# A change to a kernel

A Trainium2 kernel in raw Bass. Each change is traced through the code before it is run; then its result is given, and at the end why.

## The inputs

From the reference program:

~~~python
D_MODEL = 2048
BATCH = 1
SEQ = 256
DEPTH = 1
DEC_BATCH = 8
DEC_SEQ = 8
PAST_LEN = 1024
PAGE_SIZE = 128
ATT_HEADS = 8
HEAD_DIM = 128
ATT_W = ATT_HEADS * HEAD_DIM
SSM_W = D_MODEL - ATT_W
SSM_GROUP = 16
SSM_GROUPS = SSM_W // SSM_GROUP
SSM_STATE = 64
D_FF = 5632
CONV_W = 3
Q_BLOCK = 128
N_MOD = 6
IN_COLS = 3 * ATT_W + SSM_W + 2 * D_MODEL
DN_ALPHA = (2.0 * DEPTH) ** 0.25
DN_BETA = (8.0 * DEPTH) ** -0.25
LN_EPS = 1e-5
SB_BIAS_LO = -7.0
SB_BIAS_HI = -5.0
kernel_name = 'stick_breaking_s5_hybrid_step'
~~~

The reference program's inputs, by name, type and shape:

~~~text
x_prompt: float32 [1, 256, 2048]
x_sample: float32 [8, 8, 2048]
cache_k: float32 [1, 80, 128, 8, 128]
cache_v: float32 [1, 80, 128, 8, 128]
state_ssm_re: float32 [1, 8, 64, 64]
state_ssm_im: float32 [1, 8, 64, 64]
state_conv: float32 [1, 8, 2, 11264]
page_table: int32 [8, 8]
c_prompt: float32 [1, 2048]
c_sample: float32 [8, 2048]
w_ada: float32 [1, 2048, 12288]
b_ada: float32 [1, 12288]
w_in: float32 [1, 2048, 8192]
w_att_br: float32 [1, 1024, 2048]
w_ssm_br: float32 [1, 1024, 2048]
w_out: float32 [1, 2048, 2048]
sb_bias: float32 [1, 8]
ssm_a_re: float32 [1, 64, 64]
ssm_a_im: float32 [1, 64, 64]
ssm_log_dt: float32 [1, 64]
ssm_b_re: float32 [1, 64, 64, 16]
ssm_b_im: float32 [1, 64, 64, 16]
ssm_c_re: float32 [1, 64, 16, 64]
ssm_c_im: float32 [1, 64, 16, 64]
ssm_d: float32 [1, 1024]
w_glu: float32 [1, 1024, 1024]
b_glu: float32 [1, 1024]
ln1_g: float32 [1, 2048]
ln1_b: float32 [1, 2048]
w_up: float32 [1, 2048, 11264]
conv_w: float32 [1, 3, 11264]
conv_b: float32 [1, 11264]
w_down: float32 [1, 5632, 2048]
ln2_g: float32 [1, 2048]
ln2_b: float32 [1, 2048]
~~~

## The kernel

This version passes the check below. Parts that the changes do not touch are left out, as marked.

~~~python
import math
import concourse.bass as bass
from concourse import mybir
P = 128
F32 = mybir.dt.float32
F32R = mybir.dt.float32r
I32 = mybir.dt.int32
ALU = mybir.AluOpType
ACT = mybir.ActivationFunctionType
ds = bass.ds
D = 2048
NP = 256
SB, ST = 8, 8
T = NP + SB * ST
# ... lines 15 to 17 left out
GROUPS, GC, GS = 64, 16, 64
FF = 5632
PAGE, PAGES = 128, 8
KD = D // P
KA = AW // P
JF = FF // P
MODS = 6
NC = 1 + SB
CHUNK = 8
CP = NP // CHUNK
CT = CP + SB
GB = P // GC
# ... lines 30 to 34 left out
QUARTERS = [12, 12, 10, 10]
# ... lines 36 to 42 left out
class Own:
# ... lines 44 to 47 left out
    def end(self, passes):
        assert self.k == self.per_pass, (self.k, self.per_pass)
        self.count, self.index = self.count + passes * self.per_pass, None
    def mark(self, instruction):
        instruction.then_inc(self.sem, 1)
        if self.index is None:
            self.count += 1
        else:
            self.k += 1
# ... lines 57 to 59 left out
    def step(self, instruction):
        self.mark(instruction)
        self.settle()
def hybrid_step(nc, x_prompt, x_sample, cache_k, cache_v, state_ssm_re, state_ssm_im, state_conv, page_table,
# ... lines 64 to 66 left out
                y_prompt, y_sample, k_prompt, v_prompt, ssm_re_prompt, ssm_im_prompt, conv_prompt,
                k_sample, v_sample, ssm_re_sample, ssm_im_sample, conv_sample):
    n_phys = cache_k.shape[1]
    S = {}
    def sem(name):
        S[name] = nc.alloc_semaphore(name)
# ... lines 73 to 76 left out
    CH = T * 4
# ... lines 78 to 85 left out
    mod = at("mod", [P, MODS * KD, NC], small)
    par = at("par", [P, 256], small + 3456)
# ... lines 88 to 99 left out
    xT = at("xT", [P, KD, T], r_x)
    hH, hL = (at(n, [P, KD, T], r_h + i * KD * CH, F32R) for i, n in enumerate(("hH", "hL")))
# ... lines 102 to 108 left out
    crows = at("crows", [NC, D], r_h + 24576)
    csil = at("csil", [NC, D], r_h + 32768)
# ... lines 111 to 121 left out
    cT = at("cT", [P, KD, NC], r_tail2 + 4352 + 5120)
    cHL = at("cHL", [P, KD, 2 * NC], r_small2, F32R)
    ada_rows = at("ada_rows", [2 * NC, BLOCK], r_small2 + 1152)
    add_up = at("add_up", [2 * NC, NC], r_small2 + 3200)
# ... lines 126 to 145 left out
    kh = at("kh", [P, NP], r_small2 + 4096)
# ... lines 147 to 168 left out
    fin = at("fin", [GROUPS, NC, P], r_small2)
# ... lines 170 to 179 left out
    mu, var, sd, rstd, newton = (at(n, [P, T], r_u + (KD + i) * CH) for i, n in enumerate(("mu", "var", "sd", "rstd", "newton")))
    res = [at(f"res{i}", [P, T], r_u + (KD + 5 + i) * CH) for i in range(2)]
    conv_raw = at("conv_raw", [2 * JF, SB * 2, P], r_u + (KD + 7) * CH)
    conv_st = at("conv_st", [P, SB * 2, 2 * JF], r_small2)
    fH, fL = (at(n, [P, QUARTERS[0], T], r_u + i * QUARTERS[0] * CH, F32R) for i, n in enumerate(("fH", "fL")))
    yacc = at("yacc", [P, KD, T], r_u + 24 * CH)
# ... lines 186 to 189 left out
    rows_out = at("rows_out", [P, NC * 2, 2 * JF], r_f + 6 * EB + CH)
    rows_t = at("rows_t", [2 * JF, NC * 2, P], r_h)
    ytok = at("ytok", [P, 3, D], r_ring)
# ... lines 193 to 198 left out
    for name in ("c_landed x_landed params_landed ssm_landed pages_landed silu_ready ident_ready consts_ready "
                 "flipped flips_read ada_copied ada_turned ada_mod prep_act prep_dve v_ready w_flipped w_read "
                 "w1_stored taps_stored p_stored zeros_stored p_ready mod_ready h_ready hi_done split_done chunk_done half_hi half_split half_done own_act "
                 "own_dve own_pool ytk_turned proj_ready u_stored v_stored k_stored vtok_read "
                 "head_staged pz_done state_step bias_landed carried p_exp_in p_ln p_s p_cs p_arg p_w p_pv att_p q_staged z_copied zn_copied z_turned pv_rows o_act o_dve vnew_landed "
                 "k_flipped kt_dve kt_act scored s_z s_e_in s_ln s_s s_r s_cs s_arg s_w s_pv att_s zn_done "
# ... lines 205 to 211 stand in the diff
    uraw_landed, w1_landed, kt_landed, pt_landed, y_stored = ([sem(f"{n}{i}") for i in range(2)] for n in (
        "uraw_landed", "w1_landed", "kt_landed", "pt_landed", "y_stored"))
    kpage_landed = [sem(f"kpage_landed{i}") for i in range(KSLOTS)]
    vpage_landed = [sem(f"vpage_landed{i}") for i in range(PAGES)]
    acc_free = [sem(f"acc_free{i}") for i in range(2)]
# ... lines 217 to 220 left out
    MERGE, OUT = GLU + KA, GLU + KA + 4 * KD
    FFN = OUT + KD
    stages = [("glu", GLU, KA // 4, [KA] * 4), ("merge", MERGE, KD, [KD, KA, KD, KA]),
              ("out", OUT, KD // 4, [KD] * 4)]
    def nth_pair(n):
        return (n - (GLU - 4 * KA)) // 2
# ... lines 227 to 229 left out
    n0, j0 = FFN, 0
    for q, nj in enumerate(QUARTERS):
        stages.append((f"up{q}", n0, nj // 2, [KD] * 4))
        stages.append((f"down{q}", n0 + 2 * nj, KD // 4, [nj] * 4))
        n0, j0 = n0 + 2 * nj + KD, j0 + nj
# ... lines 235 to 256 left out
    def passes(eng, stage, own, per_pass, body):
        n = passes_of[stage]
        with eng.Fori(0, n - 1) as i:
            if own:
                own.begin(i, per_pass)
            body(i, ks_of[stage])
            if own:
                own.end(n - 1)
        body(n - 1, ks_of[next_of[stage]] if stage in next_of else None)
    def samples(ap):
        return ap[:, NP:T].rearrange("p (b t) -> p b t", b=SB)
    def late(t):
        return t[:, NP + 2:EXT].rearrange("p (b t) -> p b t", b=SB)[:, :, 0:ST]
    def per_sample(ap):
        return ap.unsqueeze(2).to_broadcast([P, SB, ST])
    def setup_turns():
        yield [(csil[0:NC, k * P:(k + 1) * P], NC) for k in range(KD)], P, cT[:].rearrange("p k c -> p (k c)")
        yield [(pr[:, i, :], P) for i in range(2)], P, par[:]
        yield [(prw[:, i, :], 2 * JF) for i in range(3)] + [(prd[:], KA)], P, cw[:]
        yield [(a_raw[:, i, :], GROUPS) for i in range(2)], P, small64[:, 0:2, :]
        for dst, v in ((b1, 0), (b2, 1)):
            for half in range(2):
                src = b_raw[:].rearrange("g v (p n) -> g (v p) n", n=GC)
                yield ([(src[:, v * GS:v * GS + P, 8 * half + n], GROUPS) for n in range(8)], P,
                       dst[:].rearrange("p g n -> p n g")[:, 8 * half:8 * half + 8, :])
        for dst, v in ((c1, 0), (c2, 1)):
            for half in range(2):
                src = c_raw[:].rearrange("g n v p -> g n (v p)")
                yield ([(src[:, 8 * half + n, v * GS:v * GS + P], GROUPS) for n in range(8)], P,
                       dst[:].rearrange("p g n -> p n g")[:, 8 * half:8 * half + 8, :])
        for k in range(KD):
            yield ([(xrows[0:min(P, T - t * P), t, k * P:(k + 1) * P], min(P, T - t * P)) for t in range(3)], P, xT[:, k, :])
# ... lines 289 to 307 left out
    def rows_out_turns():
        for first in range(0, NC * 2, 4):
            n = min(4, NC * 2 - first)
            yield [(rows_out[:, first + r, :], P) for r in range(n)], 2 * JF, rows_t[:, first:first + n, :]
    def y_turns():
        for quarter in range(4):
            for t in range(3):
                rows = min(P, T - t * P)
                yield ([(xT[:, 4 * quarter + c, t * P:t * P + rows], P) for c in range(4)], rows,
                       ytok[0:rows, t, quarter * 512:(quarter + 1) * 512])
    def width(sources):
        return sum(w for _, w in sources)
    rows_copied = []
    block = nc.Block()
    with block:
        @block.sync
        def _(sp):
            sp.dma_start(crows[0:1, :], c_prompt).then_inc(S["c_landed"], 16)
            sp.dma_start(crows[1:NC, :], c_sample).then_inc(S["c_landed"], 16)
            def load(n, s, K, src):
                sp.wait_ge(S["split_done"], n + 1)
                alone(sp)
                sp.dma_start(ring[s][:, 0:K, :], src).then_inc(ring_landed[s], 16)
# ... lines 331 to 417 left out
            yt = y_tok[0:NP].rearrange("(t p) d -> p t d", p=P)
            sp.dma_start(ytk[:, 0:2, :], yt).then_inc(S["ytk_landed"], 16)
            sp.dma_start(ytk[0:SB * ST, 2, :], y_tok[NP:T]).then_inc(S["ytk_landed"], 16)
# ... lines 421 to 433 left out
            sp.dma_start(conv_raw[:], state_conv[0].rearrange("b i (r c) -> r (b i) c", c=P)).then_inc(S["conv_landed"], 16)
            j0 = 0
            for q, nj in enumerate(QUARTERS):
                n0 = first_of[f"up{q}"]
                with sp.Fori(0, nj // 2) as i:
                    for cc in range(4):
                        column = (j0 + cc // 2) * P + (cc % 2) * FF
                        load(i * 4 + (n0 + cc), cc, KD, w_up_d[:, :, ds(i * (2 * P) + column, P)])
                n0 = first_of[f"down{q}"]
                with sp.Fori(0, KD // 4) as i:
                    for cc in range(4):
                        load(i * 4 + (n0 + cc), cc, nj, w_down_d[:, j0:j0 + nj, ds((i * 4 + cc) * P, P)])
                j0 += nj
            sp.wait_ge(S["flips_read"], 60)
# ... lines 448 to 458 stand in the diff
            pool.sem_inc(S["ug_ready"], 2)
            own = Own(pool, S["own_pool"])
            own.mark(g.memset(zeros[:], 0.0))
            own.mark(g.memset(ident[:], 0.0))
# ... lines 463 to 480 left out
            g.tensor_scalar(sign[:, 1:2], sign[:, 0:1], -1.0, None, ALU.mult).then_inc(S["consts_ready"], 1)
            pool.dma_start(taps_d[P:P + 112], zeros[:]).then_inc(S["zeros_stored"], 16)
            pool.wait_ge(S["prep_dve"], 1)
            def out_of_state(i, first=False):
# ... lines 485 to 491 left out
                own.mark(g.tensor_tensor(blocks(PT), power(pows[0]), rows(c1), ALU.mult))
                own.step(g.tensor_tensor(blocks(PX), power(pows[1]), rows(c2), ALU.mult))
# ... lines 494 to 513 left out
            def store_rows(prompt, sample, src, name):
                pool.dma_start(prompt.rearrange("(t p) c -> p t c", p=P), src[:, 0:2, :]).then_inc(S[name], 16)
                pool.dma_start(sample, src[0:SB * ST, 2, :]).then_inc(S[name], 16)
            pool.wait_ge(S["flips_read"], f + 6)
            store_rows(u_tok[0:NP], u_tok[NP:T], stage, "u_stored")
            pool.wait_ge(S["flips_read"], f + 12)
            store_rows(v_prompt[0, 0].rearrange("t h d -> t (h d)"), v_sample[0].rearrange("b t h d -> (b t) (h d)"), vtok, "v_stored")
            pool.wait_ge(S["flips_read"], f + 18)
            store_rows(k_prompt[0, 0].rearrange("t h d -> t (h d)"), k_sample[0].rearrange("b t h d -> (b t) (h d)"), kstage, "k_stored")
            def attend(i, front=True, back=True):
                j = i - 1
                if front:
                    pool.wait_ge(S["scored"], i * PAGES + 2)
                    g.tensor_copy(q_block[:].rearrange("p (h c) -> p h c", h=HEADS)[:, :, 0:ST],
                                  projT[:, KA:2 * KA, ds(i * ST + NP, ST)]).then_inc(S["q_staged"], 1)
                if back:
                    pool.wait_ge(S["p_pv"], j + 1)
                    own.step(g.tensor_copy(kh[:].unsqueeze(1), projT[:, ds(j + 2 * KA, 1), 0:NP]))
                    g.tensor_copy(vh[:], vtok[:, 0:2, ds(j * HD, HD)]).then_inc(S["head_staged"], 1)
                if back:
# ... lines 534 to 536 left out
                    for p in range(PAGES - 3, -1, -1):
                        ins = g.tensor_tensor(sR[:, p, :], sR[:, p + 1, :], sS[:, p + 1, :], ALU.add)
                        if p:
                            own.step(ins)
                        else:
                            ins.then_inc(S["s_r"], 1)
# ... lines 543 to 581 left out
            with pool.Fori(0, BATCHES // 2 - 1) as i:
                out_pair(i)
            out_pair(BATCHES // 2 - 1, last=True)
            pool.wait_ge(S["flips_read"], f + 18 + 2 + 3)
# ... lines 586 to 591 stand in the diff
                own.mark(g.memset(e[:, 0:2], 0.0))
            own.settle()
            j0 = 0
            done = 0
            for q, nj in enumerate(QUARTERS):
                with pool.Fori(0, nj // 2) as i:
                    own.begin(i, 8)
                    for cc in range(4):
                        block_no = i * 2 + (j0 + cc // 2 + (cc % 2) * JF)
                        tail = ext[cc][:, NP + 2:EXT].rearrange("p (b t) -> p b t", b=SB)
                        n = i * 4 + (done + cc)
                        pool.wait_ge(S["ext_read"], n + 1)
                        own.settle()
                        g.tensor_copy(tail[:, :, 0:2], conv_st[:, :, ds(block_no, 1)].rearrange("p (b i) o -> p b (i o)", b=SB)).then_inc(S["halo"], 1)
                        pool.wait_ge(S["conv_ev"], n + 1)
                        own.mark(g.tensor_copy(rows_out[:, 0:2, ds(block_no, 1)], ext[cc][:, NP:NP + 2].unsqueeze(2)))
                        pool.wait_ge(acc_free[cc % 2], i * 2 + (nth_pair(first_of[f"up{q}"]) + cc // 2 + 2))
                        own.mark(g.tensor_copy(rows_out[:, 2:2 + 2 * SB, ds(block_no, 1)].rearrange("p (b i) o -> p b (i o)", b=SB), tail[:, :, ST:ST + 2]))
                    own.end(nj // 2)
                j0 += nj
# ... lines 612 to 617 stand in the diff
                pool.wait_ge(S[name], n)
            for e in range(2):
                pool.wait_ge(y_stored[e], 8 * BATCHES)
        @block.tensor
        def _(pe):
            t = nc.tensor
            turned = [0]
            def turn(turns, ready=None):
                for n, (sources, rows, _) in enumerate(turns):
                    if ready and n in ready:
                        ready[n]()
                    if turned[0] >= 4:
                        pe.wait_ge(S["flips_read"], turned[0] - 3)
                    b, c = bank[4 + turned[0] % 4], 0
                    for src, w in sources:
                        k = src.shape[0]
                        last = t.transpose(b[0:rows, c:c + w], src, ident[0:k, 0:k])
                        c += w
                    last.then_inc(S["flipped"], 1)
                    turned[0] += 1
# ... lines 638 to 646 left out
            turn(setup[:1], {0: lambda: pe.wait_ge(S["silu_ready"], 1)})
            def ada_unit(n, buf, block_no, unit):
# ... lines 649 to 652 left out
                rows = bank[2][0:2 * NC, :]
# ... lines 654 to 658 left out
            def ada_turn(block_no):
                pe.wait_ge(S["ada_copied"], block_no + 2)
                pe.wait_ge(S["ada_mod"], block_no + 1)
                for c in range(BLOCK // P):
                    last = t.matmul(bank[3][:, c * NC:(c + 1) * NC], ada_rows[:, c * P:(c + 1) * P], add_up[:], start=True, stop=True)
# ... lines 664 to 668 left out
            turn(setup[1:12], {0: lambda: pe.wait_ge(S["params_landed"], 9 * 16), 2: lambda: pe.wait_ge(S["ssm_landed"], 11 * 16)})
# ... lines 670 to 673 left out
            turn(setup[12:], {0: lambda: pe.wait_ge(S["x_landed"], 32)})
# ... lines 675 to 688 left out
            def product(n, cc, K, half_n, high, low, buf=None, ready=None):
                pe.wait_ge(S["split_done"], n + (1 + RING))
                pe.wait_ge(acc_free[cc % 2], half_n + 1)
# ... lines 692 to 694 left out
                for k in range(K):
                    if ready:
                        pe.wait_ge(ready, k + 1)
# ... lines 698 to 701 left out
            def products(i, n0, cc, K, high, low, ready=None):
                product(i * 4 + (n0 + cc), cc, K, i * 2 + (nth_pair(n0) + cc // 2), high, low, None, ready)
            with pe.Fori(0, KA) as i:
                for x, (kind, m) in enumerate(items):
# ... lines 706 to 708 left out
                    else:
                        product(n, m, KD, i * 2 + m // 2, hH, hL, x % 3, S["h_ready"] if m == 0 else None)
                        if m % 2:
                            ada_turn(i * 2 + (2 * UNITS + m // 2))
            for a_ in acc_free:
                pe.wait_ge(a_, nth_pair(GLU) + 1)
            turn(proj_turns())
            pe.wait_ge(S["consts_ready"], 1)
            pe.wait_ge(S["flips_read"], turned[0])
            def attend(i, front=True, back=True):
# ... lines 719 to 735 left out
                def new_scores():
                    pe.wait_ge(S["q_staged"], i + 1)
                    alone(pe)
                    for h in range(HEADS):
                        last = t.matmul(bank[6][0:HQ, 0:ST], q_block[:, h * HQ:(h + 1) * HQ],
                                        projT[:, 2 * KA + h, ds(i * ST + NP, ST)], start=(h == 0), stop=(h == HEADS - 1))
# ... lines 742 to 749 left out
                def head_scores():
# ... lines 751 to 754 left out
                    t.matmul(bank[4][:, 0:NP], kh[:, 0:P], q[:, 0:NP], start=True, stop=True)
                    t.matmul(bank[4][:, NP:NP + P], kh[:, P:NP], q[:, P:NP], start=True, stop=True).then_inc(S["pz_done"], 1)
                def sums():
# ... lines 758 to 762 left out
                    t.matmul(bank[4][:, P:NP], ones[:], pS[:, NP:NP + P], start=False, stop=True).then_inc(S["p_cs"], 1)
# ... lines 764 to 767 left out
                def outputs():
                    pe.wait_ge(S["p_w"], j + 1)
                    pe.wait_ge(S["s_w"], j + 1)
                    t.matmul(bank[4][:, 0:NP], vh[:, 0, :], pe_[:, 0:NP], start=True, stop=False)
                    t.matmul(bank[4][:, P:NP], vh[:, 1, :], pe_[:, NP:NP + P], start=False, stop=True).then_inc(S["p_pv"], 1)
# ... lines 773 to 850 left out
            turn(state_turns())
            pe.wait_ge(S["scanned"], 1)
            turn(final_state_turns())
            pe.wait_ge(S["flips_read"], turned[0])
# ... lines 855 to 876 left out
            passes(pe, "glu", None, 0, lambda i, _: [products(i, GLU, cc, KA, ygH, ygL) for cc in range(4)])
            pe.wait_ge(S["s_ready"], KA)
            operands = [(hH, hL), (attH, attL), (hH, hL), (sH, sL)]
            pe.sem_inc(S["half_done"], 1)
            with pe.Fori(0, KD) as i:
                for x, (cc, k0, more) in enumerate(pieces_of_merge):
# ... lines 883 to 887 left out
                    if k0 == 0:
                        pe.wait_ge(acc_free[cc % 2], i * 2 + (nth_pair(MERGE) + cc // 2 + 1))
                    acc = bank[cc % 2][:, 0:T]
                    for k in range(KA):
                        t.matmul(acc, a[:, k, :], high[:, k0 + k, :], start=(k0 == 0 and k == 0), stop=False)
                        t.matmul(acc, a[:, k, :], low[:, k0 + k, :], start=False, stop=False)
                        last = t.matmul(acc, b[:, k, :], high[:, k0 + k, :], start=False, stop=(not more and k == KA - 1))
# ... lines 895 to 902 stand in the diff
                    pe.wait_ge(S["squared"], KD * nth + k + 1)
                    last = t.matmul(bank[3][:, 0:T], mean_of[:], centred_sq[:, k, :], start=(k == 0), stop=(k == KD - 1))
                last.then_inc(S["var_done"], 1)
            pe.wait_ge(S["conv_landed"], 16)
            turn(conv_state_turns())
            layer_norm(0)
            down = 0
            for q, nj in enumerate(QUARTERS):
                n0 = first_of[f"up{q}"]
                passes(pe, f"up{q}", None, 0, lambda i, _, n0=n0: [products(i, n0, cc, KD, hH, hL, S["h2_ready"] if cc == 0 and n0 == FFN else None) for cc in range(4)])
                down += nj
                pe.wait_ge(S["f_ready"], down + 1)
                n0 = first_of[f"down{q}"]
                passes(pe, f"down{q}", None, 0, lambda i, _, n0=n0, nj=nj: [products(i, n0, cc, nj, fH, fL) for cc in range(4)])
# ... lines 917 to 924 stand in the diff
            own = Own(act, S["own_act"])
            act.sem_inc(S["ada_copied"], 1)
            act.sem_inc(S["z_copied"], 1)
            act.sem_inc(S["w_read"], 1)
            act.sem_inc(S["kt_act"], 1)
            act.sem_inc(S["y_read"], 2)
            for s in acc_free:
# ... lines 932 to 944 left out
            def split_high(n, cc, K, n4, buf=None):
                act.wait_ge(ring_landed[cc], n4 * 16 + 16)
                act.wait_ge(S["chunk_done"], n + 1 if buf is None else n)
                a.activation(wH[cc % 2 if buf is None else buf][:, 0:K, :], ring[cc][:, 0:K, :], ACT.Copy).then_inc(S["hi_done"], 1)
            def split_ahead(i, n0, cc, next_ks, own_ks):
                c = cc + 2
                if c < 4:
                    split_high(i * 4 + (n0 + c), c, own_ks[c], i + n0 // 4)
                elif next_ks:
                    split_high(i * 4 + (n0 + c), c - 4, next_ks[c - 4], i + (n0 // 4 + 1))
            def start_stream(n0, ks):
                for c in range(2):
                    split_high(n0 + c, c, ks[c], n0 // 4)
            def wait_product(i, n0, cc):
                act.wait_ge(S["chunk_done"], i * 4 + (n0 + cc + 3))
            def copy_rows(n, block_no):
                act.wait_ge(S["chunk_done"], n + 3)
                act.wait_ge(S["ada_turned"], block_no + 1)
                a.activation(ada_rows[:], bank[2][0:2 * NC, :], ACT.Copy).then_inc(S["ada_copied"], 1)
# ... lines 964 to 975 left out
            a.activation(small64[:, 7, :], small64[:, 4, :], ACT.Sin, scale=0.5).then_inc(S["prep_act"], 1)
            with act.Fori(2, UNITS) as i:
                ada_pass(i)
            def ssm_pass(i, first=False, last=False):
                for u in range(UNITS):
# ... lines 981 to 992 left out
                    a.activation(w1s[:, 0:4, :].rearrange("p g m -> p (g m)"), bank[4][:], ACT.Copy)
                    a.activation(w1s[:, 4:8, :].rearrange("p g m -> p (g m)"), bank[5][:], ACT.Copy)
                    a.activation(o_s[:], bank[6][:, 0:P], ACT.Copy).then_inc(S["w_read"], 1)
# ... lines 996 to 1009 left out
            def proj_pass(i, last=False):
                for x, (kind, m) in enumerate(items):
                    n = i * ITEMS + (PROJ + x)
                    if kind == "chunk":
                        act.wait_ge(S["chunk_done"], n + 3)
                        a.activation(projT[:, ds(i * 4 + m, 1), :].rearrange("p o t -> p (o t)"),
                                     bank[m % 2][:, 0:T], ACT.Copy).then_inc(acc_free[m % 2], 1)
# ... lines 1017 to 1024 left out
            act.wait_ge(S["flips_read"], 4 + 8 + KD + 18)
            def attend(i, front=True, back=True):
                j = i - 1
                def read_page(p):
                    act.wait_ge(S["k_flipped"], i * PAGES + (p + KSLOTS + 1))
                    act.wait_ge(S["scored"], i * PAGES + (p + 1))
                    a.activation(kTp[p % 2][:, 4:8, :].rearrange("p h k -> p (h k)"), bank[1][:], ACT.Copy).then_inc(S["kt_act"], 1)
                def copy_scores(first):
                    act.wait_ge(S["scored"], i * PAGES + (first + 6))
                    act.wait_ge(S["z_turned"], i + 1)
                    a.activation(z_rows[:, first:first + 4, :].rearrange("p a k -> p (a k)"), bank[7][0:HQ, :], ACT.Copy).then_inc(S["z_copied"], 1)
                for p in range(PAGES):
                    if front:
                        read_page(p)
                    if front and p == 0:
                        act.wait_ge(S["zn_done"], i + 2)
                        act.wait_ge(S["z_turned"], i + 1)
                        a.activation(zn_rows[:], bank[6][0:HQ, 0:ST], ACT.Copy).then_inc(S["zn_copied"], 1)
                    if front and p == 4:
                        copy_scores(0)
                    if back and p == 1:
# ... lines 1046 to 1049 left out
                        a.activation(pe_[:], pe_[:], ACT.Ln, bias=1.0).then_inc(S["p_ln"], 1)
                        a.activation(se[:], se[:], ACT.Ln, bias=1.0).then_inc(S["s_ln"], 1)
# ... lines 1052 to 1056 left out
                if back:
                    act.wait_ge(S["pv_rows"], j + 2)
                    a.activation(o_rows[:, 0:512], bank[5][0:ST, :], ACT.Copy).then_inc(S["o_act"], 1)
# ... lines 1060 to 1067 left out
            with act.Fori(0, BATCHES) as i:
                act.wait_ge(S["ug_flipped"], i + 3)
                a.activation(U[:, ds(i * GB, GB), :].rearrange("p g c -> p (g c)"), bank[4][:, 0:GB * CT], ACT.Copy).then_inc(S["u_ready"], 1)
            def read_y(i, e):
# ... lines 1072 to 1075 left out
                for g8 in range(GB):
                    last = a.activation(Yt[e][:, :, g8, :], bank[4 + 2 * e + g8 // 4][0:CT, (g8 % 4) * P:(g8 % 4 + 1) * P]
                                        .rearrange("c (s n) -> c s n", n=GC), ACT.Copy)
# ... lines 1079 to 1090 left out
            def glu_pass(i, next_ks):
                for cc in range(4):
# ... lines 1093 to 1096 left out
                    a.activation(gate[cc % 2][:], bank[cc % 2][:, 0:T], ACT.Sigmoid,
                                 bias=par[:, P + 120 + m:P + 121 + m]).then_inc(acc_free[cc % 2], 1)
# ... lines 1099 to 1101 left out
            def high_piece(i, x):
# ... lines 1103 to 1109 left out
                a.activation(piece_buffers(x)[0], ring[cc][:, k0:k0 + KA, :], ACT.Copy).then_inc(S["half_hi" if more else "hi_done"], 1)
# ... lines 1111 to 1113 left out
            def merge_pass(i, next_ks):
                for x, (cc, _, more) in enumerate(pieces_of_merge):
                    if cc % 2 == 0 and not more:
                        wait_product(i, MERGE, cc)
                        act.wait_ge(acc_free[1], i * 2 + (nth_pair(MERGE) + cc // 2))
                        a.activation(gate[cc // 2][:], bank[0][:, 0:T], ACT.Sigmoid).then_inc(acc_free[0], 1)
# ... lines 1120 to 1127 left out
            passes(act, "out", None, 0, lambda i, ks: [split_ahead(i, OUT, cc, ks, ks_of["out"]) for cc in range(4)])
            def layer_norm(nth, g0, b0):
                for k in range(KD):
                    act.wait_ge(S["centred"], KD * nth + k + 1)
# ... lines 1132 to 1138 stand in the diff
                def up_pass(i, next_ks, n0=n0, conv=conv, q=q):
                    for cc in range(4):
                        wait_product(i, n0, cc)
                        act.wait_ge(S["halo"], i * 4 + (conv + cc + 1))
                        b = bank[cc % 2]
                        a.activation(ext[cc][:, 2:2 + NP], b[:, 0:NP], ACT.Copy).then_inc(S["conv_ev"], 1)
                        tail = ext[cc][:, NP + 2:EXT].rearrange("p (b t) -> p b t", b=SB)
                        a.activation(tail[:, :, 2:2 + ST], samples(b), ACT.Copy).then_inc(acc_free[cc % 2], 1)
                        split_ahead(i, n0, cc, next_ks, ks_of["up0"])
                        if cc % 2:
                            act.wait_ge(S["ext_read"], i * 4 + (conv + cc + 5))
                            a.activation(cvG[:, 0:EXT - 2], cvG[:, 0:EXT - 2], ACT.Gelu_apprx_tanh).then_inc(S["gelu_done"], 1)
                passes(act, f"up{q}", None, 0, up_pass)
                conv += 2 * nj
                n0 = first_of[f"down{q}"]
# ... lines 1154 to 1159 stand in the diff
            own = Own(dve, S["own_dve"])
            for name in ("ada_mod", "kt_dve", "s_e_in", "att_p", "att_s", "x_pre", "f_ready"):
                dve.sem_inc(S[name], 1)
            dve.sem_inc(S["split_done"], RING)
            dve.sem_inc(S["g_read"], 2)
            dve.sem_inc(S["ext_read"], 4)
            MUL, ADD, SUB = ALU.mult, ALU.add, ALU.subtract
            flips = [0]
            def read_turns(turns):
                for sources, rows, dst in turns:
                    dve.wait_ge(S["flipped"], flips[0] + 1)
                    src = bank[4 + flips[0] % 4][0:rows, 0:width(sources)]
                    if len(dst.shape) == 3:
                        src = src.rearrange("p (a b) -> p a b", a=dst.shape[1])
                    v.tensor_copy(dst, src).then_inc(S["flips_read"], 1)
# ... lines 1175 to 1180 left out
            dve.wait_ge(S["flips_read"], 1)
            own.mark(v.tensor_tensor(add_up[:], ident[0:2 * NC, 0:NC], ident[0:2 * NC, NC:2 * NC], ADD))
            own.step(v.tensor_copy(cHL[:, :, 0:NC], cT[:]))
            v.tensor_tensor(cHL[:, :, NC:2 * NC], cT[:], cHL[:, :, 0:NC].bitcast(F32), SUB).then_inc(S["c_split"], 1)
            def split_low(n, cc, K, buf=None):
                buf = cc % 2 if buf is None else buf
                dve.wait_ge(S["hi_done"], n + 1)
                v.tensor_tensor(wL[buf][:, 0:K, :], ring[cc][:, 0:K, :], wH[buf][:, 0:K, :].bitcast(F32), SUB)\
                    .then_inc(S["split_done"], 1)
            def ada_out(b):
                dve.wait_ge(S["ada_turned"], b + 2)
                n = BLOCK // P
                v.tensor_tensor(mod[:, ds(b * n, n), :], bank[3][:, 0:n * NC].rearrange("p (m c) -> p m c", c=NC),
                                par[:, ds(b * n, n)].unsqueeze(2).to_broadcast([P, n, NC]), ADD).then_inc(S["ada_mod"], 1)
# ... lines 1195 to 1204 left out
            dve.wait_ge(S["flips_read"], flips[0])
            steps = [0]
            def step(ins):
                own.mark(ins)
                steps[0] += 1
                if steps[0] % 5 == 0:
                    piece()
                own.settle()
# ... lines 1213 to 1215 left out
            def exponential(out, x):
                step(v.tensor_scalar(kk, x, 1.0 / math.log(2.0), None, MUL))
                step(v.tensor_scalar(kk, kk, ROUND, None, ADD))
                step(v.tensor_scalar(kk, kk, ROUND, None, SUB))
# ... lines 1220 to 1235 left out
            step(v.tensor_scalar(kk, kk, ROUND, None, SUB))
# ... lines 1237 to 1250 left out
            for n in (1, 2, 4):
# ... lines 1252 to 1256 left out
                step(v.tensor_tensor(pR[:, :, n + 1:2 * n + 1], x, y, SUB))
# ... lines 1258 to 1277 left out
            step(v.tensor_tensor(t0, t0, t1_, SUB))
# ... lines 1279 to 1289 left out
            v.tensor_tensor(bb2[:], bb2[:], bt[:], SUB).then_inc(S["prep_dve"], 1)
# ... lines 1291 to 1293 left out
            def state_weights(b):
# ... lines 1295 to 1298 left out
                for z, power, rows in ((V, revs[0], bb1), (VT, revs[1], bb2)):
                    ins = v.tensor_tensor(blocks(z), power[:, gs, :].unsqueeze(3).to_broadcast([P, GB, CHUNK, GC]),
                                          rows[:, gs, :].unsqueeze(2).to_broadcast([P, GB, CHUNK, GC]), MUL)
                    own.mark(ins)
# ... lines 1303 to 1319 left out
            def modulate(k, shift, scale, high, low, ready, tmp):
                own.mark(v.tensor_scalar(tmp[:, 0:NP], xT[:, k, 0:NP], mod[:, scale + k, 0:1], mod[:, shift + k, 0:1], MUL, ADD))
                own.step(v.tensor_tensor(samples(tmp), samples(xT[:, k, :]), per_sample(mod[:, scale + k, 1:NC]), MUL))
                own.step(v.tensor_tensor(samples(tmp), samples(tmp), per_sample(mod[:, shift + k, 1:NC]), ADD))
                own.step(v.tensor_copy(high[:, k, :], tmp))
                v.tensor_tensor(low[:, k, :], tmp, high[:, k, :].bitcast(F32), SUB).then_inc(ready, 1)
            SH1, SC1, G1, SH2, SC2, G2 = (m * KD for m in range(MODS))
            dve.wait_ge(S["ada_mod"], 1 + 2 * UNITS)
            own.step(v.tensor_scalar(mod[:, SC1:SC1 + KD, :], mod[:, SC1:SC1 + KD, :], 1.0, None, ADD))
# ... lines 1329 to 1352 left out
            own.mark(v.tensor_scalar(mod[:, G1:G1 + KD, :], mod[:, G1:G1 + KD, :], 1.0, None, ADD))
            own.step(v.tensor_scalar(mod[:, SC2:, :], mod[:, SC2:, :], 1.0, None, ADD))
# ... lines 1355 to 1360 left out
            def attend(i, front=True, back=True):
# ... lines 1362 to 1383 left out
                def log_weights():
                    dve.wait_ge(S["p_cs"], j + 1)
                    own.step(v.tensor_tensor(pz[:], pz[:], bank[4][:, 0:384], SUB))
                    v.scalar_tensor_tensor(out=pe_[:], in0=masks[:], scalar=1e30, in1=pz[:], op0=MUL, op1=ADD).then_inc(S["p_arg"], 1)
                    dve.wait_ge(S["s_cs"], j + 1)
                    own.mark(v.tensor_tensor(se[:, 0:PAGES, :], sz[:, 0:PAGES, :], bank[3][:].rearrange("p (a c) -> p a c", a=PAGES), SUB))
                    own.step(v.tensor_tensor(sz[0:ST, PAGES, :], sz[0:ST, PAGES, :], bank[4][0:ST, 384:384 + HQ], SUB))
                    v.scalar_tensor_tensor(out=se[0:ST, PAGES, :], in0=mask_new[:], scalar=1e30, in1=sz[0:ST, PAGES, :], op0=MUL, op1=ADD)\
                        .then_inc(S["s_arg"], 1)
                def outputs():
                    dve.wait_ge(S["p_pv"], j + 2)
                    o = bank[4][:, 0:NP].unsqueeze(1)
                    own.step(v.tensor_copy(attH[:, ds(j, 1), 0:NP], o))
                    v.tensor_tensor(attL[:, ds(j, 1), 0:NP], o, attH[:, ds(j, 1), 0:NP].bitcast(F32), SUB).then_inc(S["att_p"], 1)
# ... lines 1398 to 1401 left out
                    cols = ds(j * ST + NP, ST)
                    own.step(v.tensor_copy(attH[:, :, cols], o))
                    v.tensor_tensor(attL[:, :, cols], o, attH[:, :, cols].bitcast(F32), SUB).then_inc(S["att_s"], 1)
# ... lines 1405 to 1430 left out
            dve.wait_ge(S["flips_read"], flips[0])
# ... lines 1432 to 1456 left out
            for c in range(KA):
# ... lines 1458 to 1462 left out
                if c >= 1:
                    dve.wait_ge(S["y_gelu"], c)
                    own.step(v.tensor_copy(ygH[:, c - 1, :], ygl[(c - 1) % 2][:]))
                    v.tensor_tensor(ygL[:, c - 1, :], ygl[(c - 1) % 2][:], ygH[:, c - 1, :].bitcast(F32), SUB).then_inc(S["y_ready"], 1)
# ... lines 1467 to 1469 left out
            v.tensor_tensor(ygL[:, c - 1, :], ygl[(c - 1) % 2][:], ygH[:, c - 1, :].bitcast(F32), SUB).then_inc(S["y_ready"], 1)
            start_stream(GLU, ks_of["glu"])
            for m in range(KA):
                i, cc = m // 4, m % 4
                dve.wait_ge(S["y_ready"], KA)
                dve.wait_ge(acc_free[cc % 2], nth_pair(GLU + m) + 2)
# ... lines 1476 to 1479 left out
                v.tensor_tensor(sL[:, m, :], part[0][:], sH[:, m, :].bitcast(F32), SUB).then_inc(S["s_ready"], 1)
                split_ahead(i, GLU, cc, ks_of["glu"] if i == 0 else None, ks_of["glu"])
            def low_piece(i, x):
# ... lines 1483 to 1486 left out
                v.tensor_tensor(low, ring[cc][:, k0:k0 + KA, :], high.bitcast(F32), SUB).then_inc(S["half_split" if more else "split_done"], 1)
            for x in range(3):
                low_piece(0, x)
            def merge_pass(i, more):
                for x, (cc, _, _) in enumerate(pieces_of_merge):
                    if cc % 2:
                        h = cc // 2
                        dve.wait_ge(acc_free[0], i * 2 + (nth_pair(MERGE) + h + 2))
                        dve.wait_ge(S["chunk_done"], i * 4 + (MERGE + cc + 3))
                        v.tensor_tensor(part[h][:], bank[1][:, 0:T], gate[h][:], MUL).then_inc(acc_free[1], 1)
                    if cc == 3:
                        dve.wait_ge(acc_free[1], i * 2 + (nth_pair(MERGE) + 3))
# ... lines 1499 to 1504 left out
                merge_pass(i, True)
            merge_pass(KD - 1, False)
            dve.wait_ge(S["merged_ready"], KD)
            dve.wait_ge(S["chunk_done"], OUT + 2)
            for k in range(KD):
                own.step(v.tensor_copy(mH[:, k, :], merged[:, k, :]))
                v.tensor_tensor(mL[:, k, :], merged[:, k, :], mH[:, k, :].bitcast(F32), SUB).then_inc(S["m_ready"], 1)
            def residual(src, m, gain, ready, free=None):
                r = res[0]
                col = mod[:, ds(m + gain, 1), :].rearrange("p o c -> p (o c)")
                own.mark(v.tensor_scalar(r[:, 0:NP], src[:, 0:NP], col[:, 0:1], None, MUL))
                ins = v.tensor_tensor(samples(r[:]), samples(src), per_sample(col[:, 1:NC]), MUL)
                if free:
                    ins.then_inc(free[0], 1)
                    own.settle()
                    dve.wait_ge(free[0], free[1])
                else:
                    own.step(ins)
                x = xT[:, ds(m, 1), :].rearrange("p o t -> p (o t)")
                v.scalar_tensor_tensor(out=x, in0=x, scalar=ALPHA, in1=r[:], op0=MUL, op1=ADD).then_inc(ready, 1)
            def out_pass(i, next_ks):
                for cc in range(4):
                    dve.wait_ge(S["chunk_done"], i * 4 + (OUT + cc + 3))
                    dve.wait_ge(S["x_pre"], i * 4 + (cc + 1))
# ... lines 1529 to 1535 stand in the diff
                    v.tensor_tensor(xT[:, k, :], xT[:, k, :], mu[:], SUB).then_inc(S["centred"], 1)
                dve.wait_ge(S["var_done"], nth + 1)
                v.tensor_scalar(var[:], bank[3][:, 0:T], EPS, None, ADD).then_inc(S["var_ready"], 1)
                dve.wait_ge(S["sd_ready"], nth + 1)
                own.step(v.reciprocal(rstd[:], sd[:]))
# ... lines 1541 to 1558 stand in the diff
                n0 = first_of[f"up{q}"]
                def up_pass(i, next_ks):
                    for cc in range(4):
                        split_ahead(i, n0, cc, next_ks, ks_of["up0"])
                        n = i * 4 + (done + cc)
                        ch = i * 2 + (j0 + cc // 2 + (cc % 2) * JF)
                        dst = cvG if cc % 2 else cvV
                        dve.wait_ge(S["halo"], n + 1)
                        dve.wait_ge(S["conv_ev"], n + 1)
                        dve.wait_ge(acc_free[cc % 2], i * 2 + (nth_pair(n0) + cc // 2 + 2))
                        e = ext[cc]
                        own.step(v.tensor_scalar(dst[:, 0:EXT - 2], e[:, 0:EXT - 2], cw[:, ds(ch, 1)], par[:, ds(ch + P, 1)], MUL, ADD))
                        own.step(v.scalar_tensor_tensor(out=dst[:, 0:EXT - 2], in0=e[:, 1:EXT - 1], scalar=cw[:, ds(ch + 2 * JF, 1)], in1=dst[:, 0:EXT - 2], op0=MUL, op1=ADD))
                        v.scalar_tensor_tensor(out=dst[:, 0:EXT - 2], in0=e[:, 2:EXT], scalar=cw[:, ds(ch + 4 * JF, 1)],
                                               in1=dst[:, 0:EXT - 2], op0=MUL, op1=ADD).then_inc(S["ext_read"], 1)
                        dve.wait_ge(S["ext_read"], n + 5)
                        if cc % 2:
                            j = i * 2 + cc // 2
                            dve.wait_ge(S["gelu_done"], i * 2 + (pairs + cc // 2 + 1))
                            dve.wait_ge(S["f_ready"], i * 2 + (pairs + cc // 2 + 1))
                            own.mark(v.tensor_tensor(prod[:, 0:NP], cvV[:, 0:NP], cvG[:, 0:NP], MUL))
                            own.step(v.tensor_tensor(samples(prod[:]), late(cvV), late(cvG), MUL))
                            own.step(v.tensor_copy(fH[:, ds(j, 1), :], prod[:].unsqueeze(1)))
                            v.tensor_tensor(fL[:, ds(j, 1), :], prod[:].unsqueeze(1), fH[:, ds(j, 1), :].bitcast(F32), SUB).then_inc(S["f_ready"], 1)
                passes(dve, f"up{q}", own, 14, up_pass)
                done += 2 * nj
                pairs += nj
                n0 = first_of[f"down{q}"]
                def down_pass(i, next_ks):
                    for cc in range(4):
                        dve.wait_ge(S["chunk_done"], i * 4 + (n0 + cc + 3))
                        y = yacc[:, ds(i * 4 + cc, 1), :].rearrange("p o t -> p (o t)")
                        acc = bank[cc % 2][:, 0:T]
# ... lines 1592 to 1606 stand in the diff
        "ssm_a_re", "ssm_a_im", "ssm_log_dt", "ssm_b_re", "ssm_b_im", "ssm_c_re", "ssm_c_im", "ssm_d",
        "w_glu", "b_glu", "ln1_g", "ln1_b", "w_up", "conv_w", "conv_b", "w_down", "ln2_g", "ln2_b"]
_OUTS = [(1, NP, D), (SB, ST, D), (1, 1, NP, HEADS, HD), (1, 1, NP, HEADS, HD), (1, 1, GROUPS, GS), (1, 1, GROUPS, GS),
         (1, 1, 2, 2 * FF), (1, SB, ST, HEADS, HD), (1, SB, ST, HEADS, HD), (1, SB, GROUPS, GS), (1, SB, GROUPS, GS),
         (1, SB, 2, 2 * FF)]
# ... lines 1612 to 1626 left out
~~~

## The check

Each version is built for the chip and then run in the instruction-level simulator with its race detector on. The run must end, and the outputs must be finite and agree with the reference within bounds. A version can fail by a data race, a semaphore race, a deadlock, NaN or inf, wrong values, a read of memory that it has not written, or a refusal by the build. The simulator fills memory that was never written with NaN and refuses most reads of bytes that still belong to an earlier tile.

## Change 1, to the kernel above

~~~diff
--- before.py
+++ after.py
@@ -205,7 +205,7 @@
                  "ug_ready ug_flipped g_swapped swap_ready u_ready g_done g_read h0_landed scanned "
                  "us_ready y_done y_read state_stored ytk_landed y_pre y_gelu y_ready "
                  "glu_gate s_ready m_gate m_read merged_ready m_hi m_ready x_pre mean_done centred squared var_done var_ready "
-                 "sd_ready rstd_ready normed h2_ready conv_landed halo conv_ev gelu_done f_ready ext_read rows_ready down_ready "
+                 "sd_ready rstd_ready scaled gained modulated h2_hi normed h2_ready conv_landed halo conv_ev gelu_done f_ready ext_read rows_ready down_ready "
                  "rows_stored y_out angle_ready c_split bias_spread").split():
         sem(name)
     ring_landed = [sem(f"ring_landed{i}") for i in range(RING)]
@@ -448,11 +448,13 @@
             for o, r in ((conv_prompt[0], 0), (conv_sample[0], 2)):
                 n = o.shape[0] * 2
                 sp.dma_start(o.rearrange("b i (r c) -> r (b i) c", c=P), rows_t[:, r:r + n, :]).then_inc(S["rows_stored"], 16)
-            sp.wait_ge(S["flips_read"], 72)
-            sp.dma_start(y_prompt[0].rearrange("(t p) d -> p t d", p=P), ytok[:, 0:2, :]).then_inc(S["y_out"], 16)
-            sp.dma_start(y_sample.rearrange("b t d -> (b t) d"), ytok[0:SB * ST, 2, :]).then_inc(S["y_out"], 16)
+            for n in range(4):
+                sp.wait_ge(S["flips_read"], 63 + 3 * n)
+                c = slice(n * 512, n * 512 + 512)
+                sp.dma_start(y_prompt[0].rearrange("(t p) d -> p t d", p=P)[:, :, c], ytok[:, 0:2, c]).then_inc(S["y_out"], 16)
+                sp.dma_start(y_sample.rearrange("b t d -> (b t) d")[:, c], ytok[0:SB * ST, 2, c]).then_inc(S["y_out"], 16)
             sp.wait_ge(S["rows_stored"], 32)
-            sp.wait_ge(S["y_out"], 32)
+            sp.wait_ge(S["y_out"], 128)
         @block.gpsimd
         def _(pool):
             g = nc.gpsimd
@@ -586,6 +588,11 @@
             for o, r, b in ((ssm_re_prompt, 0, 0), (ssm_im_prompt, 1, 0), (ssm_re_sample, 0, 1), (ssm_im_sample, 1, 1)):
                 n = SB if b else 1
                 pool.dma_start(o[0].rearrange("b g p -> g b p"), fin[:, b:b + n, r * GS:(r + 1) * GS]).then_inc(S["state_stored"], 16)
+            def layer_norm(nth):
+                pool.wait_ge(S["rstd_ready"], nth + 1)
+                for k in range(KD):
+                    g.tensor_tensor(xT[:, k, :], xT[:, k, :], rstd[:], ALU.mult).then_inc(S["scaled"], 1)
+            layer_norm(0)
             pool.wait_ge(S["flips_read"], f + 18 + 2 + 3 + 4)
             pool.wait_ge(S["h2_ready"], KD)
             for e in ext:
@@ -612,6 +619,7 @@
                 done += 2 * nj
             own.settle()
             rows_copied.append(own.count)
+            layer_norm(1)
             for name, n in (("u_stored", 32), ("v_stored", 32), ("k_stored", 32), ("state_stored", 64),
                             ("w1_stored", 16 * BATCHES), ("taps_stored", 16 * BATCHES),
                             ("p_stored", 16 * BATCHES)):
@@ -895,8 +903,8 @@
                     last.then_inc(S["half_done" if more else "chunk_done"], 1)
             passes(pe, "out", None, 0, lambda i, _: [products(i, OUT, cc, KD, mH, mL, S["m_ready"] if cc == 0 else None) for cc in range(4)])
             def layer_norm(nth):
-                pe.wait_ge(S["x_pre"], KD * (nth + 1) + 1)
                 for k in range(KD):
+                    pe.wait_ge(S["x_pre"], KD * nth + k + 2)
                     last = t.matmul(bank[2][:, 0:T], mean_of[:], xT[:, k, :], start=(k == 0), stop=(k == KD - 1))
                 last.then_inc(S["mean_done"], 1)
                 for k in range(KD):
@@ -917,8 +925,7 @@
             pe.wait_ge(S["own_pool"], rows_copied[0])
             turn(rows_out_turns())
             layer_norm(1)
-            pe.wait_ge(S["normed"], KD)
-            turn(y_turns())
+            turn(y_turns(), {3 * n: lambda n=n: pe.wait_ge(S["normed"], 4 * (n + 1)) for n in range(4)})
         @block.scalar
         def _(act):
             a = nc.scalar
@@ -1132,7 +1139,17 @@
                     a.activation(centred_sq[:, k, :], xT[:, k, :], ACT.Square).then_inc(S["squared"], 1)
                 act.wait_ge(S["var_ready"], nth + 1)
                 a.activation(sd[:], var[:], ACT.Sqrt).then_inc(S["sd_ready"], 1)
+            def gain(k, nth, g0, b0, ready):
+                act.wait_ge(S["scaled"], KD * nth + k + 1)
+                a.activation(xT[:, k, :], xT[:, k, :], ACT.Identity, scale=par[:, g0 + k:g0 + k + 1],
+                             bias=par[:, b0 + k:b0 + k + 1]).then_inc(ready, 1)
             layer_norm(0, 96, 112)
+            for k in range(KD + 1):
+                if k < KD:
+                    gain(k, 0, 96, 112, S["gained"])
+                if k >= 1:
+                    act.wait_ge(S["modulated"], k)
+                    a.activation(hH[:, k - 1, :], res[(k - 1) % 2][:], ACT.Copy).then_inc(S["h2_hi"], 1)
             conv = 0
             for q, nj in enumerate(QUARTERS):
                 n0 = first_of[f"up{q}"]
@@ -1154,6 +1171,8 @@
                 passes(act, f"down{q}", None, 0,
                        lambda i, ks, n0=n0, q=q: [split_ahead(i, n0, cc, ks, ks_of[f"down{q}"]) for cc in range(4)])
             layer_norm(1, P + 88, P + 104)
+            for k in range(KD):
+                gain(k, 1, P + 88, P + 104, S["normed"])
         @block.vector
         def _(dve):
             v = nc.vector
@@ -1529,7 +1548,7 @@
                     residual(bank[cc % 2][:, 0:T], i * 4 + cc, G1, S["x_pre"], (acc_free[cc % 2], i * 2 + (nth_pair(OUT) + cc // 2 + 2)))
                     split_ahead(i, OUT, cc, next_ks, ks_of["out"])
             passes(dve, "out", own, 4, out_pass)
-            def layer_norm(nth, g0, b0):
+            def layer_norm(nth):
                 dve.wait_ge(S["mean_done"], nth + 1)
                 own.step(v.tensor_copy(mu[:], bank[2][:, 0:T]))
                 for k in range(KD):
@@ -1541,18 +1560,21 @@
                 own.step(v.tensor_tensor(newton[:], rstd[:], rstd[:], MUL))
                 own.step(v.tensor_tensor(newton[:], newton[:], var[:], MUL))
                 own.step(v.tensor_scalar(newton[:], newton[:], -0.5, 1.5, MUL, ADD))
-                own.step(v.tensor_tensor(rstd[:], rstd[:], newton[:], MUL))
-                for k in range(KD):
-                    own.step(v.tensor_tensor(xT[:, k, :], xT[:, k, :], rstd[:], MUL))
-                    ins = v.tensor_scalar(xT[:, k, :], xT[:, k, :], par[:, g0 + k:g0 + k + 1], par[:, b0 + k:b0 + k + 1], MUL, ADD)
-                    if nth:
-                        ins.then_inc(S["normed"], 1)
-                    else:
-                        own.step(ins)
-                        modulate(k, SH2, SC2, hH, hL, S["h2_ready"], res[k % 2][:])
+                v.tensor_tensor(rstd[:], rstd[:], newton[:], MUL).then_inc(S["rstd_ready"], 1)
             dve.wait_ge(S["state_stored"], 64)
             read_turns(conv_state_turns())
-            layer_norm(0, 96, 112)
+            layer_norm(0)
+            for k in range(KD + 1):
+                if k < KD:
+                    dve.wait_ge(S["gained"], k + 1)
+                    tmp = res[k % 2]
+                    own.mark(v.tensor_scalar(tmp[:, 0:NP], xT[:, k, 0:NP], mod[:, SC2 + k, 0:1], mod[:, SH2 + k, 0:1], MUL, ADD))
+                    own.step(v.tensor_tensor(samples(tmp), samples(xT[:, k, :]), per_sample(mod[:, SC2 + k, 1:NC]), MUL))
+                    v.tensor_tensor(samples(tmp), samples(tmp), per_sample(mod[:, SH2 + k, 1:NC]), ADD).then_inc(S["modulated"], 1)
+                if k >= 1:
+                    dve.wait_ge(S["h2_hi"], k)
+                    v.tensor_tensor(hL[:, k - 1, :], res[(k - 1) % 2][:], hH[:, k - 1, :].bitcast(F32), SUB).then_inc(S["h2_ready"], 1)
+                    dve.wait_ge(S["h2_ready"], k)
             done, pairs = 0, 0
             j0 = 0
             for q, nj in enumerate(QUARTERS):
@@ -1592,15 +1614,14 @@
                         ins = v.tensor_tensor(y, y, acc, ADD) if q else v.tensor_copy(y, acc)
                         ins.then_inc(acc_free[cc % 2], 1)
                         split_ahead(i, n0, cc, next_ks, ks_of[f"down{q}"])
-                passes(dve, f"down{q}", None, 0, down_pass)
+                        if q == len(QUARTERS) - 1:
+                            dve.wait_ge(acc_free[cc % 2], i * 2 + (nth_pair(n0) + cc // 2 + 2))
+                            residual(y, i * 4 + cc, G2, S["x_pre"])
+                            dve.wait_ge(S["x_pre"], i * 4 + (KD + cc + 2))
+                passes(dve, f"down{q}", own, 8 if q == len(QUARTERS) - 1 else 0, down_pass)
                 j0 += nj
-            for s in acc_free:
-                dve.wait_ge(s, nth_pair(FFN + sum(2 * nj + KD for nj in QUARTERS)) + 1)
-            for m in range(KD):
-                residual(yacc[:, m, :], m, G2, S["x_pre"])
-                dve.wait_ge(S["x_pre"], KD + m + 2)
             read_turns(rows_out_turns())
-            layer_norm(1, P + 88, P + 104)
+            layer_norm(1)
             read_turns(y_turns())
 _INS = ["x_prompt", "x_sample", "cache_k", "cache_v", "state_ssm_re", "state_ssm_im", "state_conv", "page_table",
         "c_prompt", "c_sample", "w_ada", "b_ada", "w_in", "w_att_br", "w_ssm_br", "w_out", "sb_bias",
~~~

### Trace

1. Hunks in the diff's order.
- Names: new semaphores `scaled`, `gained`, `modulated`, `h2_hi`.
- Sync: `ytok` is stored in four column quarters at `flips_read` 63 + 3n, and the `y_out` total goes from 32 to 128.
- Pool: `layer_norm(nth)` waits on `rstd_ready` and multiplies `xT` by `rstd`, once before the ext memsets and once after the up passes.
- Tensor: the mean matmul waits on `x_pre` per k, and the y turns wait on `normed` in fours.
- Scalar: `gain` applies gain and bias to `xT` in place, and for the first norm writes `hH`.
- Vector: scaling leaves `layer_norm`, modulation becomes a pipelined loop over `res`, and the second residual moves into the last down pass with `per_pass` 8.

2. Output stores. `rows_out_turns` yields ceil(18/4) = 5 turns. The existing wait of 60 precedes the row stores. `y_turns` yields 12, quarter-major, so quarter n is complete at 60 + 3(n+1): 63, 66, 69, 72. Each step issues two DMAs, so the total is 4 × 2 × 16 = 128, which `sp.wait_ge(S["y_out"], 128)` asks for. Later vector copies go to other columns of `ytok`. This closes.

3. y turns on the tensor engine. Turns 0, 3, 6, 9 wait for `normed` 4, 8, 12, 16. Quarter q transposes chunks 4q to 4q+3. Scalar increments `normed` once per chunk, in order. This closes.

4. Pool scaling in norm 0. Does Pool see the centred `xT`, with the squares already read? Vector increments `centred`, Scalar waits for each and increments `squared`, the variance matmuls wait for each of those, and `var_done` leads back through `var_ready` and `sd_ready` to `v.tensor_tensor(rstd[:], rstd[:], newton[:], MUL).then_inc(S["rstd_ready"], 1)`. The preceding newton writes are settled by `own.step`. Both sides are ordered. The operands are SBUF, which Pool may access.

5. Gain and modulation. Trip k=0: Pool makes `scaled` 1, Scalar makes `gained` 1, Vector fills `res[0]` and makes `modulated` 1. Trip k=1: Scalar does `gain(1)`, then waits for `modulated` 1 and writes `hH` chunk 0. Vector makes `modulated` 2, then waits for `h2_hi` 1 and writes `hL` chunk 0. Last trip, k=16: both engines handle only chunk 15. No cycle forms, because Scalar's gain precedes its wait on `modulated`.

Is `res[k % 2]` overwritten early? At k=2, `res[0]` was last read for chunk 0, by Scalar and by the `hL` subtraction. Trip 1 ended with waits on `h2_hi` 1 and `h2_ready` 1. This closes. The third instruction's sample read follows the settle in `own.step`, and the first instruction's mark is covered by the same settle.

6. Mean waits. `x_pre` starts at 1. Norm 0 waits 2 to 17, one for each chunk written by the out pass. Norm 1 waits 18 to 33, matching the 16 residuals of the last down pass. The centring of `xT` begins only after `mean_done`, so reading chunks early does not meet a write of the same chunk.

7. Residual inside the down pass, counts. For q = 3, `residual(y, ...)` has no `free`, so it makes one `own.mark` and one `own.step`: 2 per chunk, 8 per pass, as declared. Vector first waits for the evacuation through `acc_free`, so reading `y` is ordered. Its `x_pre` wait reaches i*4 + 18 + cc: 18 first, 33 last. The counters close.

8. Residual inside the down pass, memory. Which bytes does it write? It takes `r = res[0]`. The declaration is `res = [at(f"res{i}", [P, T], r_u + (KD + 5 + i) * CH) ...]`. KD is 2048/128 = 16, so `res[0]` lies at `r_u` + 21·CH and occupies one CH (320 × 4 = 1280 bytes): bytes 26880 to 28159 past `r_u`.

The FFN operands are `fH, fL = (at(n, [P, QUARTERS[0], T], r_u + i * QUARTERS[0] * CH, F32R) ...)`. `fL` starts at `r_u` + 12·CH, and chunk 9 of it starts at `r_u` + 21·CH. `res[0]` and `fL[:, 9, :]` are exactly the same bytes.

9. Is `fL[:, 9, :]` live then? `QUARTERS` ends in 10, so up3 writes chunks j = 0 to 9, and down3 calls `products(i, n0, cc, nj, fH, fL)` with nj = 10. The body of `product` is partly left out, but `for k in range(K)` runs k = 0 to 9 and `low` is passed as `fL`. The printed merge loop uses its `low` in the same form. Each of the 16 output chunks of down3 therefore needs chunk 9 of `fL`.

10. Does anything hold the residual back until the tensor engine has finished? First trip, i=0, cc=0: Vector waits for `chunk_done` of chunk n0, evacuates bank 0, runs `split_ahead`, waits for `acc_free[0]`, then issues `own.mark(v.tensor_scalar(r[:, 0:NP], ...))` into `res[0]`. That wait covers product 0 only.

Product 1 uses bank 1. It waits for its split, which was made ahead by two chunks, and for `acc_free[1]`, which does not depend on residual 0. It may be streaming `fL[:, 9, :]` while Vector writes those bytes. Products 2 to 15 also still have to read them. No semaphore orders residual 0's writes with product 1's read of chunk 9.

A middle trip, i=2, has the same shape. Only the very last chunk, i=3, cc=3, writes `res[0]` with no product left.

11. Was this ordered before? The removed block waited for both `acc_free` semaphores at the end of all FFN products before any `residual`, so the overlay on `fL` was dead by then. That wait went with the block, and the new wait is per chunk. `yacc` starts at 24·CH, so it does not share these bytes.

12. Remaining places. Pool's second `layer_norm` waits for `rstd_ready` 2, and norm 1's `mu` to `newton` at slots 16 to 20 of `r_u` also overlie `fL`, but they are written after `mean_done`, which the tensor engine reaches after all down products. `rstd` is rewritten in norm 1 only after `gained` 16, hence after Pool's earlier reads. These close. Norm 0's `res` writes precede up0's `fL` writes on Vector itself and are waited for through `h2_ready`.

13. Weighing. The fault is a write by Vector into `res[0]` against reads by the tensor engine of `fL[:, 9, :]` in down3, unordered from the first chunk on. Later products would also multiply by residual data in place of the low part, giving wrong finite values, but the unordered access is met first and is present on every schedule. No earlier deadlock or build refusal was found. The forecast is a data race in SBUF.

Verdict before the run: it fails with a data race (chance of passing: 4 in 100).

### Result

The version read memory that it had not written, or went out of bounds.

~~~text
RuntimeError: Attempt to read data for sbuf tensor fL_198 (id: 155) accessed memory that's potentially conflicting with
  - res0_193 (line 76, 
~~~

## Trying a fix

Steps 8 to 10 already found it. The refused read of `fL` conflicts with `res0`: both occupy slot 21 of `r_u`, which is 16 + 5 for `res[0]` and 12 + 9 for `fL[:, 9, :]`. The repair needs scratch dead throughout down3; `res[1]`, slot 22, overlies only chunk 10.

~~~diff
--- before.py
+++ after.py
@@ -1530,5 +1530,5 @@
                 v.tensor_tensor(mL[:, k, :], merged[:, k, :], mH[:, k, :].bitcast(F32), SUB).then_inc(S["m_ready"], 1)
             def residual(src, m, gain, ready, free=None):
-                r = res[0]
+                r = res[0] if free else res[1]
                 col = mod[:, ds(m + gain, 1), :].rearrange("p o c -> p (o c)")
                 own.mark(v.tensor_scalar(r[:, 0:NP], src[:, 0:NP], col[:, 0:1], None, MUL))
~~~

With ten chunks in down3, `fL` ends at slot 21, and `yacc` begins at 24. Chunk 10 was last read in down1, which earlier `chunk_done` waits cover. The `x_pre` wait orders each reuse of `res[1]`, and all counts stay. The out pass passes `free`, so it keeps `res[0]`. A fault that the first message hid, in norm 1 or in Pool's new `scaled` increments, is the main remaining risk; passing is likely. Chance of passing: 84 in 100.

The patched version passed the check.

The run bears out the cause: moving the last down pass's scratch alone is enough to pass. The patched version was not run on a chip. It is a cure without added order; nothing of the change is given up, and the out pass keeps `res[0]`. The choice rests on the last quarter having at most ten chunks. The printed lines show no other place to mend, and the change's other hunks were not tested singly.

## Why change 1 failed

The check's description gives the rule: the simulator refuses most reads of bytes that still belong to an earlier tile, here `res0`, which wrote them last. Product 3 at the latest meets it, if no report ends the run before: `pe.wait_ge(acc_free[cc % 2], half_n + 1)` makes it wait until Vector has copied product 1 out of bank 1, which Vector does only in the trip after residual 0. Before the change, the residuals came after the loop of down products, behind its last `chunk_done` wait, which kept the scratch off live operands. By the code a chip would be harmed: residual data would stand in for the low part.

The trace in hindsight. Steps 8 to 11 found the overlay, the live chunk and the lost waits, and the patched version moves just that scratch. The false step is 13, in the kind of fault that it puts first. Step 10's sentence "No semaphore orders residual 0's writes with product 1's read of chunk 9." holds, and likely holds for product 2 as well (Vector's `split_ahead` is left out). Step 13 saw that later products read residual data, but did not follow `acc_free`: Vector's `ins.then_inc(acc_free[cc % 2], 1)` with cc=1 comes after `dve.wait_ge(S["x_pre"], i * 4 + (KD + cc + 2))` of the trip before, and product 3 waits for that increment. So product 3's read is ordered after the write and meets bytes of another tile.

Step 13 also took finite wrong values to follow, although the check states that it refuses such a read. It put the unordered access first without showing that the race detector would report product 1 before the ownership check fires. The runs showed no second fault.

To carry over. When work moves from after a loop into it, compare the address of each scratch tile with operands that later trips still read. Then ask of each later read whether it is unordered with the write or ordered after it, since the second is a read of another tile's bytes.
